# A change to a kernel

A Trainium2 kernel in Tile for eight cores. Each change is traced through the code before it is run; then its result is given, and at the end why.

## The inputs

From the reference program:

~~~python
D_MODEL = 1024
BATCH = 1
SEQ = 2048
DEPTH = 1
MIX_WIDTH = D_MODEL
ATT_WIDTH = MIX_WIDTH // 2
POOL_WIDTH = MIX_WIDTH - ATT_WIDTH
HEAD_DIM = 64
N_Q_HEADS = ATT_WIDTH // HEAD_DIM
N_KV_HEADS = 2
Q_PER_KV = N_Q_HEADS // N_KV_HEADS
KV_WIDTH = N_KV_HEADS * HEAD_DIM
Q_BLOCK = 128
GRID_W = 64
AXIS_ROPE_DIM = HEAD_DIM // 2
ROPE_THETA = 10000.0
POOL_WINDOWS = (2, 4, 8, 16)
N_POOL_GROUPS = len(POOL_WINDOWS)
POOL_GROUP_DIM = POOL_WIDTH // N_POOL_GROUPS
IN_PROJ_WIDTH = ATT_WIDTH + 2 * KV_WIDTH + POOL_WIDTH
D_FF = 2816
CONV_W = 3
N_MOD = 6
EPS = 1e-6
kernel_name = "hybrid_gqa_pool_convffn_adaln_block"
_drawn_inputs = setup_float32
def setup_float32(seed: int = 0) -> dict:
    key = jax.random.key(0)
    ks = jax.random.split(key, 16)
    f32 = jnp.float32
    nrm = lambda k, shape, s: jax.random.normal(k, shape, f32) * s
    return {
        "x": nrm(ks[0], (BATCH, SEQ, D_MODEL), 1.0),
        "c": nrm(ks[1], (BATCH, D_MODEL), 1.0),
        "w_ada": nrm(ks[2], (DEPTH, D_MODEL, N_MOD * D_MODEL), 0.5 * D_MODEL ** -0.5),
        "b_ada": nrm(ks[3], (DEPTH, N_MOD * D_MODEL), 0.01),
        "norm1_g": 1.0 + nrm(ks[4], (DEPTH, D_MODEL), 0.02),
        "w_in": nrm(ks[5], (DEPTH, D_MODEL, IN_PROJ_WIDTH), D_MODEL ** -0.5),
        "q_norm_g": 1.0 + nrm(ks[6], (DEPTH, HEAD_DIM), 0.02),
        "k_norm_g": 1.0 + nrm(ks[7], (DEPTH, HEAD_DIM), 0.02),
        "w_pool": nrm(ks[8], (DEPTH, N_POOL_GROUPS, POOL_GROUP_DIM, POOL_GROUP_DIM), POOL_GROUP_DIM ** -0.5),
        "pool_scale": 1.0 + nrm(ks[9], (DEPTH, POOL_WIDTH), 0.1),
        "w_out": nrm(ks[10], (DEPTH, MIX_WIDTH, D_MODEL), MIX_WIDTH ** -0.5),
        "norm2_g": 1.0 + nrm(ks[11], (DEPTH, D_MODEL), 0.02),
        "w_up": nrm(ks[12], (DEPTH, D_MODEL, 2 * D_FF), D_MODEL ** -0.5),
        "conv_w": nrm(ks[13], (DEPTH, CONV_W, 2 * D_FF), CONV_W ** -0.5),
        "conv_b": nrm(ks[14], (DEPTH, 2 * D_FF), 0.01),
        "w_down": nrm(ks[15], (DEPTH, D_FF, D_MODEL), D_FF ** -0.5),
    }
def setup_float32(seed=0):
    import zlib
    import numpy as np
    out = dict(_drawn_inputs(seed))
    spreads = {}
    factors = {'b_ada': 5.252,
     'norm1_g': 8.0,
     'q_norm_g': 8.0,
     'k_norm_g': 8.0,
     'pool_scale': 2.97,
     'norm2_g': 8.0,
     'conv_b': 34.441}
    for name, (base, spread) in spreads.items():
        noise = np.random.default_rng([zlib.crc32(name.encode()), seed]).standard_normal(out[name].shape)
        drawn = base * np.exp(spread * noise) if base else spread * noise
        out[name] = __import__('jax').numpy.asarray(drawn.astype(out[name].dtype))
    for name, factor in factors.items():
        out[name] = (out[name] * factor).astype(out[name].dtype)
    return out
def setup_inputs():
    return {k: jnp.asarray(v).astype(jnp.bfloat16) for k, v in setup_float32(0).items()}
~~~

## The kernel

This version passes the check below. Parts that the changes do not touch are left out, as marked.

~~~python
import numpy as np
import concourse.bass as bass
from concourse import mybir
from concourse.libnrt import PhysicalAddress, get_dma_mask_from_physical, logical_to_physical_core_id
F32 = mybir.dt.float32
BF = mybir.dt.bfloat16
FH = mybir.dt.float16
ACT = mybir.ActivationFunctionType
ALU = mybir.AluOpType
AX = mybir.AxisListType
NC = 8
T = 2048
D = 1024
TL = T // NC
KC = D // 128
DFF = 2816
MF = DFF // 128
EPS = 1e-6
GRP = [list(range(NC))]
WINS = (2, 4, 8, 16)
MA = 16
WARM = 20
MSC = 128.0
MSC2 = float(np.array([MSC, MSC], np.float16).view(np.float32)[0])
def input_shard_spec():
    sh = ("core_a", "core_b", "hbm")
    return {"c": (None, sh), "w_ada": (None, sh, None)}
def _table():
    t = np.arange(T)
    row = (t // 64).astype(np.float32)
    col = (t % 64).astype(np.float32)
    inv = (1.0 / (np.float32(10000.0) ** (np.arange(0, 32, 2, dtype=np.float32) / np.float32(32)))).astype(np.float32)
    ar, ac = row[:, None] * inv[None], col[:, None] * inv[None]
    cr, sr, cc, sc = np.cos(ar), np.sin(ar), np.cos(ac), np.sin(ac)
    rope = np.concatenate([cr, cr, cc, cc, -sr, sr, -sc, sc], axis=1).astype(np.float32)
    order = np.array(list(range(0, 64)) + list(range(192, 256)) + list(range(64, 192)))
    tab = np.zeros((NC, 128, 464), np.float32)
    for r in range(NC):
        tab[r, :, 0:128] = np.eye(128)
        tab[r, :, 128:256] = rope[r * TL + order[0:128]]
        tab[r, :, 256:384] = rope[r * TL + order[128:256]]
        for i in range(8):
            tab[r, :, 384 + i] = 1.0 if r * TL - 8 + i >= 0 else 0.0
            tab[r, :, 392 + i] = 1.0 if r * TL + TL + i < T else 0.0
        for g, w in enumerate(WINS):
            for i in range(16):
                q = r * TL + (i if i < 8 else TL - 16 + i)
                lo, hi = max(q - w // 2, 0), min(q + w // 2 - 1, T - 1)
                tab[r, :, 400 + g * 16 + i] = w / (hi - lo + 1)
    return tab.reshape(NC * 128, 464)
def kernel(tc, ins, outs):
# ... lines 52 to 54 left out
    sync_dep = mybir.DependencyInfo(mybir.DependencyClass.Sync, mybir.DependencyReason.DATA)
    def after(inst, prev):
        tc.add_manual_dep(inst.ins, prev.ins.name, sync_dep, reason="order of loads")
        return inst
    with (
        tc.sbuf_pool(name="c", bufs=1) as cp,
        tc.sbuf_pool(name="xw", bufs=1, reuse_waits="tile") as xp,
        tc.sbuf_pool(name="uw", bufs=1, reuse_waits="tile") as up_,
    ):
        pid = nc.sync.partition_id()
# ... lines 65 to 69 left out
        ep = ep_cm.__enter__()
        def banks(tag, n, bufs):
            return lambda name=tag, dt=F32: pp.tile([128, n * (512 if dt == F32 else 1024)], dt, name=name, tag=tag, bufs=bufs)
        psA, psB, psV, psT = banks("a", 2, 2), banks("b", 1, 2), banks("v", 1, 1), banks("t", 1, 1)
        mk = ep.tile([128, TL], FH, name="mk")
        mva = ep.tile([128, 2, 2, 65], BF, name="mva")
        KA = xp.tile([128, NC, 2, TL], FH, name="KA", offset=32768)
        VA = ep.tile([128, NC, 260], BF, name="VA")
        qA = [ep.tile([128, 4, 2, 128], FH, name=f"qA{t}") for t in range(2)]
        zt = [ep.tile([128, 128], FH, name=f"z{i}") for i in range(2)]
        hx = cp.tile([128, 10, 16], BF, name="hx")
        mhalf = cp.tile([128, 8], F32, name="mhalf")
        def constants():
            nc.vector.memset(mhalf[:], -0.5)
            nc.vector.memset(mva[:], 1.0)
            for t in range(2):
                nc.vector.memset(qA[t][64:128, :, 0, :], 0.0)
                nc.vector.memset(qA[t][0:64, :, 1, :], 0.0)
                nc.vector.memset(zt[t][:], 0.0)
                nc.vector.memset(hx[:, 9 * t, :], 0.0)
        x = ins["x"]
        one = cp.tile([128, 1], F32, name="one")
        nc.vector.memset(one[:], 1.0)
        warm = cp.tile([128, 1], F32, name="warm")
        nc.scalar.activation(warm[:], one[:], ACT.Exp)
        constants()
        c_sb = cp.tile([128, 1], BF, name="c_sb")
        nc.sync.dma_start(out=c_sb[:], in_=ins["c"][:, :].rearrange("o p -> p o"))
        wa = xp.tile([128, 6 * D], BF, name="wa", offset=0)
        nc.sync.dma_start(out=wa[:, 0 : 2 * D], in_=ins["w_ada"][0, :, 0 : 2 * D])
        xt = [cp.tile([128, D], BF, name=f"xt{i}") for i in range(2)]
        xh = cp.tile([16, D], BF, name="xh")
        tab = cp.tile([128, 464], F32, name="tab")
        base = nc.sync.snap(pid * TL)
        nc.sync.dma_start(out=xt[0][0:64, :], in_=x[0, bass.ds(base, 64), :])
        nc.sync.dma_start(out=xt[0][64:128, :], in_=x[0, bass.ds(base + 192, 64), :])
# ... lines 106 to 111 left out
        idf = tab[:, 0:128]
        rope = tab[:, 128:384].rearrange("p (t c) -> p t c", t=2)
        edge = tab[:, 384:464]
        r1 = cp.tile([68, 128], BF, name="r1")
        r2 = cp.tile([128, 128], BF, name="r2")
        r3 = cp.tile([48, 128], BF, name="r3")
        gqk = cp.tile([128, 2, 64], BF, name="gqk")
        cwr = ins["conv_w"][0].flatten().rearrange("(a b) -> a b", b=128)
        rows = lambda a: a.rearrange("(a b) -> a b", b=128)
# ... lines 121 to 126 left out
        wi = xp.tile([128, KC, 1280], BF, name="wi", offset=12288)
        wiv = ins["w_in"][0].rearrange("(k p) n -> p k n", p=128)
        nc.sync.dma_start(out=wi[:, :, 512:768], in_=wiv[:, :, 512:768])
        ce = cp.tile([128, 1], F32, name="ce")
        nc.scalar.activation(ce[:], c_sb[:], ACT.Exp, scale=-1.0)
        nc.vector.tensor_scalar(ce[:], ce[:], 1e38, 1.0, ALU.min, ALU.add)
        cr = cp.tile([128, 1], F32, name="cr")
        nc.vector.reciprocal(cr[:], ce[:])
        ca = cp.tile([128, 1], FH, name="ca")
# ... lines 136 to 138 left out
        idh = cp.tile([128, 128], FH, name="idh")
        nc.vector.tensor_copy(idh[:], idf)
        idb = cp.tile([128, 128], BF, name="idb")
        nc.vector.tensor_copy(idb[:], idf)
        sel = cp.tile([8, 8, 128], FH, name="sel")
        nc.gpsimd.tensor_copy(sel[:], idf[0:8, 0:8].unsqueeze(2).to_broadcast([8, 8, 128]))
        mods = cp.tile([128, 48], F32, name="mods")
        ptl = cp.tile([128, 48], F32, name="ptl")
        pta = [cp.tile([128, NC, 16], F32, name="pta0"), cp.tile([128, NC, 32], F32, name="pta1")]
        def ada_mm(i):
            lo, hi = ((0, 16), (16, 48))[i]
            ps = psV("ada")
            for t in range(lo, hi):
                nc.tensor.matmul(ps[:, t : t + 1], lhsT=wa[:, t * 128 : (t + 1) * 128], rhs=ca[:], start=True, stop=True)
            nc.vector.tensor_copy(ptl[:, lo:hi], ps[:, lo:hi])
        def ada_ag(i):
            lo, hi = ((0, 16), (16, 48))[i]
            with tc.collective(replica_groups=GRP, shared_outs=[pta[i][:]], sems=1) as cc:
                inc = cc.remote_dma_broadcast_einops(pta[i][:], ptl[:, lo:hi], remote_sem=cc.sems[0], repeat="R p f -> S p R f")
                trig = cc.last_trigger
                cc.wait_inc(cc.sems[0], inc, acquire=[pta[i][:]])
            return trig
        def ada_sum(i):
            lo, hi = ((0, 16), (16, 48))[i]
            nc.vector.tensor_reduce(mods[:, lo:hi], pta[i][:].rearrange("p r t -> p t r"), AX.X, ALU.add)
            nc.vector.tensor_add(mods[:, lo:hi], mods[:, lo:hi], cols[:, lo:hi])
        cols = cp.tile([128, 68], F32, name="cols")
        cwc = cp.tile([128, 176], F32, name="cwc")
        pst = psT("rt", BF)
        nc.tensor.transpose(pst[:, 0:68], r1[:, :], idb[0:68, 0:68])
        nc.vector.tensor_copy(cols[:], pst[:, 0:68])
        ada_mm(0)
        trig = ada_ag(0)
        ada_sum(0)
        for o in (0, 256):
            after(nc.sync.dma_start(out=wi[:, :, o : o + 256], in_=wiv[:, :, o : o + 256]), trig)
        after(nc.sync.dma_start(out=wa[:, 2 * D : 6 * D], in_=ins["w_ada"][0, :, 2 * D : 6 * D]), trig)
        for o in (768, 1024):
            after(nc.sync.dma_start(out=wi[:, :, o : o + 256], in_=wiv[:, :, o : o + 256]), trig)
        wpl = cp.tile([128, 4, 128], BF, name="wpl")
        after(nc.sync.dma_start(out=wpl[:], in_=ins["w_pool"][0].rearrange("g c d -> c g d")), trig)
        n1, n2 = cols[:, 48:56], cols[:, 56:64]
        psc, cvb = cols[:, 64:68], cwc[:, 132:176]
        a1 = cp.tile([128, 8], F32, name="a1")
        nc.vector.scalar_tensor_tensor(a1[:], mods[:, 8:16], 1.0, n1, ALU.add, ALU.mult)
        b1 = mods[:, 0:8]
        if True:
            def rstd_of(ms, name, w=1, parts=128):
                r = ep.tile([128, w], F32, name=name)
                nc.vector.tensor_scalar(r[0:parts], ms, EPS, None, ALU.add)
                nc.gpsimd.tensor_tensor(r[0:parts], r[0:parts], mhalf[0:parts, 0:w], ALU.pow)
                return r
            hT = up_.tile([128, KC, 272], FH, name="hT", offset=49152)
# ... lines 192 to 194 left out
            for i, (xx, p) in enumerate(((xt[0], 128), (xt[1], 128), (xh, 16))):
                ms = ep.tile([128, 1], F32, name=f"ms{i}")
                sq = ep.tile([128, D], BF, name="sq", bufs=1, tag="sq")
                nc.scalar.activation(sq[0:p], xx[0:p, :], ACT.Square, scale=1.0 / 32, accum_out=ms[0:p])
                r = rstd_of(ms[0:p], f"n1_{i}", 1, p)
                xn = ep.tile([128, D], FH, name="xn", bufs=2 if i < 2 else 1, tag="xn" if i < 2 else "xnh")
# ... lines 201 to 205 left out
            hraw = ep.tile([128, KC, 16], F32, name="hraw")
            nc.vector.tensor_copy(hraw[:], psh[:].rearrange("p (k c) -> p k c", k=KC)[:, :, 0:16])
            wps = psA("warm")
            for i in range(WARM):
                nc.tensor.matmul(wps[:, 0:256], lhsT=idh[:], rhs=xn0[:, 0:256], start=True, stop=True)
            rg = cp.tile([128, 2, 2, 2, 64], F32, name="rg")
            gf = cp.tile([128, 2, 64], F32, name="gf")
            nc.gpsimd.tensor_copy(gf[:, 1, :], gqk[:, 1, :])
            nc.gpsimd.tensor_scalar(gf[:, 0, :], gqk[:, 0, :], 0.125, 0.0, ALU.mult, ALU.add)
            for z in (1, 0):
                for t in range(2):
# ... lines 217 to 220 left out
                    for b in range(2):
                        nc.gpsimd.tensor_mul(ov[:, :, b, :], sv[:, :, b, :], gv[:, :, 1 - b, :])
            def rope_of(ps, nh, t, z, t1, t2):
                pv = ps.rearrange("p (h d) -> p h d", d=64)
                t1v = t1.rearrange("p (h d) -> p h d", d=64)
                nc.vector.tensor_mul(t1v, pv, rg[:, t, z, 0, :].unsqueeze(1).to_broadcast([128, nh, 64]))
                p5 = ps.rearrange("p (h a b i) -> p h a b i", a=2, b=2, i=16)
                o5 = t2.rearrange("p (h a b i) -> p h a b i", a=2, b=2, i=16)
                s5 = rg[:, t, z, 1, :].rearrange("p (a b i) -> p a b i", a=2, b=2)
                for b in range(2):
                    nc.vector.tensor_mul(
                        o5[:, :, :, b, :], p5[:, :, :, 1 - b, :],
                        s5[:, :, b, :].unsqueeze(1).to_broadcast([128, nh, 2, 16]),
                    )
                nc.vector.tensor_add(t1, t1, t2)
            def mean_sq(ps, nh, name):
                sq = ep.tile([128, 512], F32, name="rsq", bufs=1, tag="rsq")
                nc.scalar.activation(sq[:, 0 : nh * 64], ps, ACT.Square, scale=0.125)
                ss = ep.tile([128, nh], F32, name=name)
                nc.vector.tensor_reduce(ss[:], sq[:, 0 : nh * 64].rearrange("p (h d) -> p h d", d=64), AX.X, ALU.add)
                return rstd_of(ss[:], name + "r", nh)
            qp = [ep.tile([128, 512], FH, name=f"qp{t}") for t in range(2)]
            kr = ep.tile([128, 2, 128], FH, name="kr")
            kt1 = ep.tile([128, 2, 128], F32, name="kt1")
            kt2 = ep.tile([128, 2, 128], F32, name="kt2")
            ksq = ep.tile([128, 2, 128], F32, name="ksq")
            kss = ep.tile([128, 4], F32, name="kss")
            def q_mm(t):
                ps = psA("q")[:, 0:512]
                for k in range(KC):
                    nc.tensor.matmul(ps, lhsT=hT[:, k, t * 128 : (t + 1) * 128], rhs=wi[:, k, 0:512], start=k == 0, stop=k == KC - 1)
                return ps
            def q_rope(t, ps):
                r = mean_sq(ps, 8, f"q{t}")
                t1 = ep.tile([128, 512], F32, name="rt1", bufs=1, tag="rt1")
                t2 = ep.tile([128, 512], F32, name="rt2", bufs=1, tag="rt2")
                rope_of(ps, 8, t, 0, t1[:], t2[:])
                nc.vector.tensor_mul(
                    qp[t][:].rearrange("p (j g d) -> p j g d", g=2, d=64), t1[:].rearrange("p (g j d) -> p j g d", g=2, d=64),
                    r[:].rearrange("p (g j) -> p j g", g=2).unsqueeze(3).to_broadcast([128, 4, 2, 64]),
                )
            def q_T(t):
                pt = psT("qT", FH)
                for j in range(4):
                    nc.tensor.transpose(pt[:, j * 128 : (j + 1) * 128], qp[t][:, j * 128 : (j + 1) * 128], idh[:])
                ptv = pt[:, 0:512].rearrange("p (j c) -> p j c", j=4)
                nc.scalar.copy(qA[t][0:64, :, 0, :], ptv[0:64])
                nc.vector.tensor_copy(qA[t][64:128, :, 1, :], ptv[64:128])
            ORDERED = {mybir.EngineType.PE, mybir.EngineType.Activation, mybir.EngineType.DVE}
            with tc.manual_schedule(engines=ORDERED):
# ... lines 271 to 294 left out
                for t in range(2):
                    nc.tensor.transpose(pt[:, t * 128 : (t + 1) * 128], kr[:, t, :], idh[:])
                nc.vector.tensor_copy(mk[:], pt[:, 0:256])
                q_rope(0, q0)
                ada_mm(1)
                q_T(0)
            with tc.collective(replica_groups=GRP, shared_outs=[KA[:], VA[:]], sems=2) as cc:
                i1 = cc.remote_dma_broadcast_einops(KA[0:64, :, 0, :], mk[0:64, :], remote_sem=cc.sems[0], repeat="R p f -> S p R f")
                i1 += cc.remote_dma_broadcast_einops(KA[64:128, :, 1, :], mk[64:128, :], remote_sem=cc.sems[0], repeat="R p f -> S p R f")
                i2 = cc.remote_dma_broadcast_einops(VA[:], mva[:].rearrange("p t g d -> p (t g d)"), remote_sem=cc.sems[1], repeat="R p f -> S p R f")
                cc.wait_inc(cc.sems[0], i1, acquire=[KA[:]])
                cc.wait_inc(cc.sems[1], i2, acquire=[VA[:]])
            trig = ada_ag(1)
            chain = [trig] * 3
            def load(o, i):
                d = after(nc.sync.dma_start(out=o, in_=i), chain[-3])
                chain.append(d)
            ht = ep.tile([128, KC, 16], F32, name="ht")
            def halo_h():
                nc.vector.tensor_mul(ht[:], hraw[:], a1[:].unsqueeze(2).to_broadcast([128, KC, 16]))
                nc.vector.tensor_add(hT[:, :, 256:272], ht[:], b1.unsqueeze(2).to_broadcast([128, KC, 16]))
            att = [ep.tile([128, 8, 64], BF, name=f"att{t}") for t in range(2)]
            units = [(t, j) for t in range(2) for j in range(4)]
            mxs = {}
            def scores(c):
                u, ch = divmod(c, 4)
                t, j = units[u]
                if ch == 0:
                    mxs[u] = ep.tile([128, 4, 2], F32, name="mx", bufs=2, tag="mx")
                ps = psA("s")[:].rearrange("p (g n) -> p g n", g=2)
                for g in range(2):
                    p = slice(64 * g, 64 * g + 64)
                    nc.tensor.matmul(ps[:, 1 - g, :], lhsT=qA[t][p, j, g, :], rhs=KA[p, 2 * ch : 2 * ch + 2, g, :], start=True, stop=True)
                nc.vector.tensor_reduce(mxs[u][:, ch, :], ps, AX.X, ALU.max)
            def row_max(u):
                m2 = ep.tile([128, 2], F32, name="m2", bufs=2, tag="m2")
                nc.vector.tensor_reduce(m2[:], mxs[u][:].rearrange("p c g -> p g c"), AX.X, ALU.max)
                nc.vector.tensor_scalar(zt[u % 2][:].rearrange("p (a b) -> p a b", a=2)[:, :, 0], m2[:], -1.0 / MSC, None, ALU.mult)
            def max_rows(u):
                t, j = units[u]
                pz = psT("zT", FH)
                nc.tensor.transpose(pz[:, 0:128], zt[u % 2][:], idh[:])
                nc.scalar.copy(qA[t][64:128, j, 0, :], pz[64:128, 0:128])
                nc.scalar.copy(qA[t][0:64, j, 1, :], pz[0:64, 0:128])
            def probs(u, kp):
                t, j = units[u]
                st = psB("st")
                for i in range(4):
                    kk, g = i // 2, i % 2
                    nc.tensor.matmul(
                        st[:, i * 128 : (i + 1) * 128], lhsT=KA[:, kp, g, kk * 128 : (kk + 1) * 128], rhs=qA[t][:, j, g, :],
                        start=True, stop=True,
                    )
                pe = ep.tile([128, 512], BF, name="pe", tag="pe", bufs=5)
                nc.scalar.activation(pe[:], st[:], ACT.Exp)
                return pe
            def values(kp, pe, pv):
                for i in range(4):
                    kk, g = i // 2, i % 2
                    nc.tensor.matmul(
                        pv[:, g * 65 : g * 65 + 65], lhsT=pe[:, i * 128 : (i + 1) * 128],
                        rhs=VA[:, kp, kk * 130 + g * 65 : kk * 130 + g * 65 + 65],
                        start=kp == 0 and i == 0, stop=kp == 7 and i >= 2, skip_group_check=True,
                    )
            def normalise(u, pv):
                t, j = units[u]
                pvv = pv[:, 0:130].rearrange("p (g d) -> p g d", g=2)
                rs = ep.tile([128, 2], F32, name="rs", bufs=2, tag="rs")
                nc.vector.reciprocal(rs[:], pvv[:, :, 64])
                nc.vector.tensor_mul(
                    att[t][:].rearrange("p (g j) d -> p g j d", g=2)[:, :, j, :], pvv[:, :, 0:64],
                    rs[:].unsqueeze(2).to_broadcast([128, 2, 64]),
                )
            up = up_.tile([128, 4, 272], F32, name="up", offset=57344)
            pooled = up_.tile([128, 4, TL], BF, name="pooled", offset=61696)
            catT = [ep.tile([128, KC, 128], BF, name=f"catT{t}") for t in range(2)]
            ends = lambda a: a.rearrange("p (a b) -> p a b", b=64)[:, 0:4:3, :]
            def pool_group(g):
                ps = psB("pool")
                for k in range(KC):
                    nc.tensor.matmul(ps[:, 0:272], lhsT=wi[:, k, 768 + g * 128 : 896 + g * 128], rhs=hT[:, k, :], start=k == 0, stop=k == KC - 1)
                u = up[:, g, :]
                nc.scalar.copy(ends(u[:, 8:264]), ps[:, 0:128].rearrange("p (a b) -> p a b", b=64))
                nc.scalar.copy(u[:, 72:200], ps[:, 128:256])
                nc.scalar.copy(u.rearrange("p (a b) -> p a b", b=8)[:, 0:34:33, :], ps[:, 256:272].rearrange("p (a b) -> p a b", b=8))
            wss = [up_.tile([128, 272], F32, name=f"ws{i}", offset=53504 + i * 1088) for i in range(3)]
            def pool_sums(g):
                u = up[:, g, :]
                ue = u.rearrange("p (a b) -> p a b", b=8)[:, 0:34:33, :]
                nc.gpsimd.tensor_mul(ue, ue, edge[:, 0:16].rearrange("p (a b) -> p a b", b=8))
                w = WINS[g]
                s, n, h = u, 272, 1
                while h < w:
                    d = wss[[1, 2, 4, 8].index(h) % 3]
                    nc.gpsimd.tensor_add(d[:, 0 : n - h], s[:, 0 : n - h], s[:, h:n])
                    s, n, h = d, n - h, h * 2
                o = 8 - w // 2
                eg = edge[:, 16 + g * 16 : 32 + g * 16]
                nc.gpsimd.tensor_mul(s[:, o : o + 8], s[:, o : o + 8], eg[:, 0:8])
                nc.gpsimd.tensor_mul(s[:, o + 248 : o + 256], s[:, o + 248 : o + 256], eg[:, 8:16])
                nc.gpsimd.tensor_scalar(s[:, o : o + 256], s[:, o : o + 256], 1.0 / w, 0.0, ALU.mult, ALU.add)
                nc.gpsimd.tensor_sub(pooled[:, g, :], s[:, o : o + 256], u[:, 8:264])
            def pool_mix(g):
                ps2 = psT("pmix", F32)
                nc.tensor.matmul(ps2[:, 0:256], lhsT=wpl[:, g, :], rhs=pooled[:, g, :], start=True, stop=True)
                sc = psc[:, g : g + 1]
                nc.scalar.mul(catT[0][:, 4 + g, :].rearrange("p (a b) -> p a b", b=64), ends(ps2[:, 0:256]), sc)
                nc.scalar.mul(catT[1][:, 4 + g, :], ps2[:, 64:192], sc)
            def conv_cols():
                pc = psT("ct", BF)
                nc.tensor.transpose(pc[:, 0:128], r2[:, :], idb[:])
                nc.tensor.transpose(pc[:, 128:176], r3[:, :], idb[0:48, 0:48])
                nc.scalar.copy(cwc[:], pc[:, 0:176])
            a2 = ep.tile([128, 8], F32, name="a2")
            b2 = mods[:, 24:32]
            gb = [ep.tile([128, D], FH, name="g1bc"), cp.tile([128, D], FH, name="g2bc")]
            g1b, g2b = gb
            gc = [ep.tile([128, 8], FH, name=f"gc{i}") for i in range(2)]
            gr = ep.tile([8, 2, 128], FH, name="gr")
            def gates():
                nc.vector.scalar_tensor_tensor(a2[:], mods[:, 32:40], 1.0, n2, ALU.add, ALU.mult)
                for i, o in ((0, 16), (1, 40)):
                    nc.vector.tensor_copy(gc[i][:], mods[:, o : o + 8])
            def gates_T():
                pg = psT("gT", FH)
                for i in range(2):
                    nc.tensor.transpose(pg[0:8, i * 128 : (i + 1) * 128], gc[i][:], idh[:])
                nc.scalar.copy(gr[:], pg[0:8, 0:256].rearrange("p (i c) -> p i c", i=2))
            def gate_bc(i, n):
                ps = psT("gbc", F32)
                for k in range(4):
                    nc.tensor.matmul(ps[:, k * 128 : (k + 1) * 128], lhsT=sel[:, n * 4 + k, :], rhs=gr[:, i, :], start=True, stop=True)
                nc.scalar.copy(gb[i][:, n * 512 : (n + 1) * 512], ps[:])
            x1 = [cp.tile([128, D], F32, name=f"x1_{t}") for t in range(2)]
            h2T = cp.tile([128, KC, 258], BF, name="h2T")
            hm = ep.tile([128, 16], BF, name="hm")
            def att_cols(t, ks):
                af = att[t][:].rearrange("p h d -> p (h d)")
                pt = psT("attT", BF)
                for i, k in enumerate(ks):
                    nc.tensor.transpose(pt[:, i * 128 : (i + 1) * 128], af[:, k * 128 : (k + 1) * 128], idb[:])
                for i, k in enumerate(ks):
                    nc.scalar.copy(catT[t][:, k, :], pt[:, i * 128 : (i + 1) * 128])
            def mix_part(t, n, ps, ks, last):
                for k in ks:
                    nc.tensor.matmul(ps, lhsT=catT[t][:, k, :], rhs=wo[:, k, n * 512 : (n + 1) * 512], start=False, stop=last and k == ks[-1])
            def fold_gate():
                for k in (4, 5, 6, 7, 0, 1, 2, 3):
                    nc.gpsimd.tensor_mul(wo[:, k, :], wo[:, k, :], g1b[:])
            def mix_x(t, n, ps):
                nc.tensor.matmul(ps, lhsT=idb[:], rhs=xt[t][:, n * 512 : (n + 1) * 512], start=True, stop=False)
            def residual(t, n, ps):
                sl = slice(n * 512, (n + 1) * 512)
                if n == 0:
                    n2r[t] = ep.tile([128, 2], F32, name=f"s2_{t}")
                sq = ep.tile([128, 512], BF, name="sq2", bufs=2, tag="sq2")
                nc.scalar.activation(sq[:], ps, ACT.Square, scale=1.0 / 32, accum_out=n2r[t][:, n : n + 1])
                nc.vector.tensor_copy(x1[t][:, sl], ps)
            n2r = {}
            def norm2_rstd(t):
                ss = n2r[t]
                s1 = ep.tile([128, 1], F32, name=f"s3_{t}")
                nc.vector.tensor_add(s1[:], ss[:, 0:1], ss[:, 1:2])
                n2r[t] = rstd_of(s1[:], f"n2_{t}")
            def norm2_xn(t):
                xn = ep.tile([128, D], FH, name="xn", bufs=2, tag="xn")
                for n in range(2):
                    sl = slice(n * 512, (n + 1) * 512)
                    if n == 0 or t == 0:
                        nc.vector.tensor_scalar(xn[:, sl], x1[t][:, sl], n2r[t][:], None, ALU.mult)
                    else:
                        nc.scalar.mul(xn[:, sl], x1[t][:, sl], n2r[t][:])
                n2r[t] = xn
            def norm2_T(t):
                xn = n2r[t]
                pts = [psT("h2T", FH), psV("h2T", FH) if t == 1 else None]
                pts[1] = pts[1] or pts[0]
                hk = lambda k: pts[k // 4][:, k * 128 : (k + 1) * 128]
                for k in range(KC):
                    nc.tensor.transpose(hk(k), xn[:, k * 128 : (k + 1) * 128], idh[:])
                n2r[t] = hk
            def norm2_out(t, ks):
                for k in ks:
                    s = n2r[t](k)
                    if t == 0:
                        o = h2T[:, k, 1:257].rearrange("p (a b) -> p a b", b=64)[:, 0:4:3, :]
                        nc.vector.tensor_scalar(o, s.rearrange("p (a b) -> p a b", b=64), a2[:, k : k + 1], b2[:, k : k + 1], ALU.mult, ALU.add)
                    elif k >= 4:
                        nc.scalar.activation(h2T[:, k, 65:193], s, ACT.Identity, scale=a2[:, k : k + 1], bias=b2[:, k : k + 1])
                    else:
                        nc.vector.tensor_scalar(h2T[:, k, 65:193], s, a2[:, k : k + 1], b2[:, k : k + 1], ALU.mult, ALU.add)
            def halo():
                nc.vector.tensor_copy(hm[:, 0:8], h2T[:, :, 1])
                nc.vector.tensor_copy(hm[:, 8:16], h2T[:, :, 256])
                with tc.collective(replica_groups=GRP, shared_outs=[hx[:]], sems=1) as cc:
                    inc = cc.remote_dma_broadcast_einops(hx[:, 1:9, :], hm[:], remote_sem=cc.sems[0], repeat="R p f -> S p R f")
                    cc.wait_inc(cc.sems[0], inc, acquire=[hx[:]])
            def halo_in():
                nc.vector.tensor_copy(h2T[:, :, 0], hx[:, bass.ds(pid_v, 1), 8:16].rearrange("p o k -> p (o k)"))
                nc.vector.tensor_copy(h2T[:, :, 257], hx[:, bass.ds(pid_v + 2, 1), 0:8].rearrange("p o k -> p (o k)"))
            mix = {}
            plan = {}
            def at(slot, f, *args):
                plan.setdefault(slot, []).append((f, args))
            def mix_start(t, n):
                if t == 0:
                    mix[t, n] = psT("mix", F32)[:]
                elif n == 0:
                    m = psA("mix")
                    mix[1, 0], mix[1, 1] = m[:, 0:512], m[:, 512:1024]
            at(4, q_T, 1)
            for i, g in enumerate(range(4)):
                at((14, 16, 18, 19)[i], pool_mix, g)
            at(6, gates)
            at(7, gates_T)
            for i in range(4):
# ... lines 511 to 532 left out
            with tc.manual_schedule(engines=ORDERED):
                halo_h()
                q_rope(1, q_mm(1))
                pool_group(0)
                pool_group(1)
                scores(0)
                scores(1)
                for g in (2, 3):
                    pool_group(g)
                    scores(g)
                for g in range(4):
                    pool_sums(g)
# ... lines 545 to 547 left out
                wo = cp.tile([128, KC, D], BF, name="wo")
# ... lines 549 to 552 left out
                wua = [up_.tile([128, KC, 2, 256], BF, name=f"wua{i}", offset=i * 8192) for i in range(MA // 2)]
# ... lines 554 to 557 left out
                wd0 = xp.tile([128, 16, D], BF, name="wd0", offset=0)
# ... lines 559 to 566 left out
                def pv_step(s2):
                    u2, kp2 = divmod(s2, 8)
                    if kp2 == 0:
                        pvs[u2] = psV("pv")
                    values(kp2, pes.pop(s2), pvs[u2])
# ... lines 572 to 590 left out
                for n in range(2):
                    mix_part(1, n, mix[1, n], (1, 3), True)
                    residual(1, n, mix[1, n])
                norm2_rstd(1)
# ... lines 595 to 600 left out
        with tc.sbuf_pool(name="late", bufs=1, reuse_waits="tile") as lp, tc.psum_pool(name="ps2", bufs=1, reuse_waits="tile") as p2:
            wub = lp.tile([128, KC, 2, (MF - MA) * 128], BF, name="wub")
            for z in range(2):
                nc.sync.dma_start(out=wub[:, :, z, :], in_=wuv[:, :, z, MA * 128 :])
            wd1 = xp.tile([128, 6, D], BF, name="wd1", offset=32768)
            nc.sync.dma_start(out=wd1[:], in_=wdv[:, 16:22, :])
            wds = [wd0[:, k, :] for k in range(16)] + [wd1[:, k, :] for k in range(6)]
            aT = lp.tile([128, MF, TL], BF, name="aT")
            for m in range(MF):
                pss = [p2.tile([128, 512], F32, name="u", tag="u", bufs=8) for _ in range(2)]
                res = []
                for z, f in enumerate((m, MF + m)):
# ... lines 613 to 616 left out
                    t0 = lp.tile([128, TL], F32, name="t0", tag="t0", bufs=2)
# ... lines 618 to 620 left out
                    t2 = lp.tile([128, TL], F32 if z == 0 else BF, name="t2", tag=f"t2{z}", bufs=3)
                    nc.vector.scalar_tensor_tensor(t2[:], ps[:, 2:258], cw(2), t0[:], ALU.mult, ALU.add)
                    res.append(t2)
                sg = lp.tile([128, TL], BF, name="sg", tag="sg", bufs=3)
# ... lines 625 to 628 left out
            evs = [up_.tile([128, NC, w], BF, name=f"ev{i}", offset=i * 8192) for i, (t, c0, w) in enumerate(pieces)]
            ov = out[0].rearrange("(r s) d -> s r d", s=TL)
            with tc.collective(replica_groups=GRP, shared_outs=[e[:] for e in evs], sems=len(pieces)) as cc:
                for i, (t, c0, w) in enumerate(pieces):
                    ps = p2.tile([128, 512], F32, name="dn", tag="u", bufs=8)
# ... lines 634 to 636 left out
                    to = lp.tile([128, 512], F32, name="to", bufs=2, tag="to")
                    nc.vector.tensor_mul(to[:, 0:w], ps[:, 0:w], g2b[:, sl])
                    ob = lp.tile([128, w], BF, name=f"ob{i}")
                    nc.vector.tensor_add(ob[:], to[:, 0:w], x1[t][:, sl])
                    ev = evs[i]
                    for arm in tc.SwitchCoreId([mybir.EngineType.Pool, mybir.EngineType.SP], n=128):
# ... lines 643 to 650 left out
                        else:
# ... lines 652 to 654 left out
                            )
                            cc.wait_entry_barrier(synchronizes=[ev[:]])
                            cc.wait_inc(cc.sems[i], inc, acquire=[ev[:]])
                            sp = ((0, 64, 0), (64, 128, 192)) if t == 0 else ((0, 128, 64),)
                            for p0, p1, s0 in sp:
# ... lines 660 to 662 left out
~~~

## The check

Each version is built for the chip and then run in the instruction-level simulator with its race detector on. The run must end, and the outputs must be finite and agree with the reference within bounds. A version can fail by a data race, a semaphore race, a deadlock, NaN or inf, wrong values, a read of memory that it has not written, or a refusal by the build. The simulator fills memory that was never written with NaN and refuses most reads of bytes that still belong to an earlier tile. Tile gives a tile its slot at its first write; tiles of one tag take their slots in the order in which the code first writes them, while other ready work may be reordered; a deadlock over slots is found when the kernel is built.

## Change 1, to the kernel above

~~~diff
--- before.py
+++ after.py
@@ -19,12 +19,13 @@
 GRP = [list(range(NC))]
 WINS = (2, 4, 8, 16)
 MA = 16
-WARM = 20
+WARM = 18
 MSC = 128.0
 MSC2 = float(np.array([MSC, MSC], np.float16).view(np.float32)[0])
 def input_shard_spec():
     sh = ("core_a", "core_b", "hbm")
     return {"c": (None, sh), "w_ada": (None, sh, None)}
+ORDER = list(range(0, 64)) + list(range(192, 256)) + list(range(64, 192))
 def _table():
     t = np.arange(T)
     row = (t // 64).astype(np.float32)
@@ -33,25 +34,34 @@
     ar, ac = row[:, None] * inv[None], col[:, None] * inv[None]
     cr, sr, cc, sc = np.cos(ar), np.sin(ar), np.cos(ac), np.sin(ac)
     rope = np.concatenate([cr, cr, cc, cc, -sr, sr, -sc, sc], axis=1).astype(np.float32)
-    order = np.array(list(range(0, 64)) + list(range(192, 256)) + list(range(64, 192)))
-    tab = np.zeros((NC, 128, 464), np.float32)
+    order = np.array(ORDER)
+    tab = np.zeros((NC, 128, 384), np.float32)
     for r in range(NC):
         tab[r, :, 0:128] = np.eye(128)
         tab[r, :, 128:256] = rope[r * TL + order[0:128]]
         tab[r, :, 256:384] = rope[r * TL + order[128:256]]
-        for i in range(8):
-            tab[r, :, 384 + i] = 1.0 if r * TL - 8 + i >= 0 else 0.0
-            tab[r, :, 392 + i] = 1.0 if r * TL + TL + i < T else 0.0
+    return tab.reshape(NC * 128, 384)
+def _bands():
+    rows = ORDER + list(range(-8, 0)) + list(range(TL, TL + 8))
+    m = np.zeros((NC, 272, 4, TL), np.float32)
+    for r in range(NC):
+        src = r * TL + np.array(rows)
         for g, w in enumerate(WINS):
-            for i in range(16):
-                q = r * TL + (i if i < 8 else TL - 16 + i)
+            for i, q in enumerate(ORDER):
+                q += r * TL
                 lo, hi = max(q - w // 2, 0), min(q + w // 2 - 1, T - 1)
-                tab[r, :, 400 + g * 16 + i] = w / (hi - lo + 1)
-    return tab.reshape(NC * 128, 464)
+                m[r, (src >= lo) & (src <= hi), g, i] = 1.0 / (hi - lo + 1)
+                m[r, src == q, g, i] -= 1.0
+    m = m.astype(np.float16).reshape(NC, 272, 4 * TL)
+    body = m[:, 0:256].reshape(NC, 2, 128, 4 * TL).transpose(0, 2, 1, 3).reshape(NC * 128, 2 * 4 * TL)
+    return np.ascontiguousarray(body), np.ascontiguousarray(m[:, 256:].reshape(NC * 16, 4 * TL))
 def kernel(tc, ins, outs):
     nc = tc.nc
     out = outs[0]
     tab_d = nc.inline_tensor(_table(), name="const_tab")
+    bands, bands_h = _bands()
+    band_d = nc.inline_tensor(bands, name="const_band")
+    bandh_d = nc.inline_tensor(bands_h, name="const_band_h")
     sync_dep = mybir.DependencyInfo(mybir.DependencyClass.Sync, mybir.DependencyReason.DATA)
     def after(inst, prev):
         tc.add_manual_dep(inst.ins, prev.ins.name, sync_dep, reason="order of loads")
@@ -99,7 +109,7 @@
         nc.sync.dma_start(out=wa[:, 0 : 2 * D], in_=ins["w_ada"][0, :, 0 : 2 * D])
         xt = [cp.tile([128, D], BF, name=f"xt{i}") for i in range(2)]
         xh = cp.tile([16, D], BF, name="xh")
-        tab = cp.tile([128, 464], F32, name="tab")
+        tab = cp.tile([128, 384], F32, name="tab")
         base = nc.sync.snap(pid * TL)
         nc.sync.dma_start(out=xt[0][0:64, :], in_=x[0, bass.ds(base, 64), :])
         nc.sync.dma_start(out=xt[0][64:128, :], in_=x[0, bass.ds(base + 192, 64), :])
@@ -111,7 +121,6 @@
         nc.scalar.dma_start(out=xh[8:16, :], in_=x[0, bass.ds(hr, 8), :])
         idf = tab[:, 0:128]
         rope = tab[:, 128:384].rearrange("p (t c) -> p t c", t=2)
-        edge = tab[:, 384:464]
         r1 = cp.tile([68, 128], BF, name="r1")
         r2 = cp.tile([128, 128], BF, name="r2")
         r3 = cp.tile([48, 128], BF, name="r3")
@@ -150,7 +159,7 @@
             ps = psV("ada")
             for t in range(lo, hi):
                 nc.tensor.matmul(ps[:, t : t + 1], lhsT=wa[:, t * 128 : (t + 1) * 128], rhs=ca[:], start=True, stop=True)
-            nc.vector.tensor_copy(ptl[:, lo:hi], ps[:, lo:hi])
+            (nc.vector.tensor_copy if i == 0 else nc.scalar.copy)(ptl[:, lo:hi], ps[:, lo:hi])
         def ada_ag(i):
             lo, hi = ((0, 16), (16, 48))[i]
             with tc.collective(replica_groups=GRP, shared_outs=[pta[i][:]], sems=1) as cc:
@@ -168,6 +177,9 @@
         nc.tensor.transpose(pst[:, 0:68], r1[:, :], idb[0:68, 0:68])
         nc.vector.tensor_copy(cols[:], pst[:, 0:68])
         ada_mm(0)
+        wps = psA("warm")
+        for i in range(WARM):
+            nc.tensor.matmul(wps[:, 0:256], lhsT=wa[:, 0:128], rhs=wa[:, 0:256], start=True, stop=True)
         trig = ada_ag(0)
         ada_sum(0)
         for o in (0, 256):
@@ -175,6 +187,10 @@
         after(nc.sync.dma_start(out=wa[:, 2 * D : 6 * D], in_=ins["w_ada"][0, :, 2 * D : 6 * D]), trig)
         for o in (768, 1024):
             after(nc.sync.dma_start(out=wi[:, :, o : o + 256], in_=wiv[:, :, o : o + 256]), trig)
+        band = up_.tile([128, 2, 4, TL], FH, name="band", offset=57344)
+        bandh = up_.tile([16, 4, TL], FH, name="bandh", offset=61440)
+        after(nc.sync.dma_start(out=band[:], in_=band_d[bass.ds(nc.sync.snap(pid * 128), 128), :].rearrange("p (t g q) -> p t g q", t=2, g=4)), trig)
+        after(nc.sync.dma_start(out=bandh[:], in_=bandh_d[bass.ds(nc.sync.snap(pid * 16), 16), :].rearrange("p (g q) -> p g q", g=4)), trig)
         wpl = cp.tile([128, 4, 128], BF, name="wpl")
         after(nc.sync.dma_start(out=wpl[:], in_=ins["w_pool"][0].rearrange("g c d -> c g d")), trig)
         n1, n2 = cols[:, 48:56], cols[:, 56:64]
@@ -206,7 +222,7 @@
             hraw = ep.tile([128, KC, 16], F32, name="hraw")
             nc.vector.tensor_copy(hraw[:], psh[:].rearrange("p (k c) -> p k c", k=KC)[:, :, 0:16])
             wps = psA("warm")
-            for i in range(WARM):
+            for i in range(WARM // 2):
                 nc.tensor.matmul(wps[:, 0:256], lhsT=idh[:], rhs=xn0[:, 0:256], start=True, stop=True)
             rg = cp.tile([128, 2, 2, 2, 64], F32, name="rg")
             gf = cp.tile([128, 2, 64], F32, name="gf")
@@ -220,19 +236,19 @@
                     ov = rg[:, t, z, 1, :].rearrange("p (a b i) -> p a b i", a=2, b=2)
                     for b in range(2):
                         nc.gpsimd.tensor_mul(ov[:, :, b, :], sv[:, :, b, :], gv[:, :, 1 - b, :])
-            def rope_of(ps, nh, t, z, t1, t2):
+            def rope_of(ps, nh, t, z, t1, t2, eng=nc.vector):
                 pv = ps.rearrange("p (h d) -> p h d", d=64)
                 t1v = t1.rearrange("p (h d) -> p h d", d=64)
-                nc.vector.tensor_mul(t1v, pv, rg[:, t, z, 0, :].unsqueeze(1).to_broadcast([128, nh, 64]))
+                eng.tensor_mul(t1v, pv, rg[:, t, z, 0, :].unsqueeze(1).to_broadcast([128, nh, 64]))
                 p5 = ps.rearrange("p (h a b i) -> p h a b i", a=2, b=2, i=16)
                 o5 = t2.rearrange("p (h a b i) -> p h a b i", a=2, b=2, i=16)
                 s5 = rg[:, t, z, 1, :].rearrange("p (a b i) -> p a b i", a=2, b=2)
                 for b in range(2):
-                    nc.vector.tensor_mul(
+                    eng.tensor_mul(
                         o5[:, :, :, b, :], p5[:, :, :, 1 - b, :],
                         s5[:, :, b, :].unsqueeze(1).to_broadcast([128, nh, 2, 16]),
                     )
-                nc.vector.tensor_add(t1, t1, t2)
+                eng.tensor_add(t1, t1, t2)
             def mean_sq(ps, nh, name):
                 sq = ep.tile([128, 512], F32, name="rsq", bufs=1, tag="rsq")
                 nc.scalar.activation(sq[:, 0 : nh * 64], ps, ACT.Square, scale=0.125)
@@ -256,6 +272,17 @@
                 t2 = ep.tile([128, 512], F32, name="rt2", bufs=1, tag="rt2")
                 rope_of(ps, 8, t, 0, t1[:], t2[:])
                 nc.vector.tensor_mul(
+                    qp[t][:].rearrange("p (j g d) -> p j g d", g=2, d=64), t1[:].rearrange("p (g j d) -> p j g d", g=2, d=64),
+                    r[:].rearrange("p (g j) -> p j g", g=2).unsqueeze(3).to_broadcast([128, 4, 2, 64]),
+                )
+            def q_rope_pool(t, ps):
+                r = mean_sq(ps, 8, f"q{t}")
+                q = ep.tile([128, 512], F32, name="q_sb")
+                nc.scalar.copy(q[:], ps)
+                t1 = ep.tile([128, 512], F32, name="pt1")
+                t2 = ep.tile([128, 512], F32, name="pt2")
+                rope_of(q[:], 8, t, 0, t1[:], t2[:], nc.gpsimd)
+                nc.gpsimd.tensor_mul(
                     qp[t][:].rearrange("p (j g d) -> p j g d", g=2, d=64), t1[:].rearrange("p (g j d) -> p j g d", g=2, d=64),
                     r[:].rearrange("p (g j) -> p j g", g=2).unsqueeze(3).to_broadcast([128, 4, 2, 64]),
                 )
@@ -295,16 +322,21 @@
                 for t in range(2):
                     nc.tensor.transpose(pt[:, t * 128 : (t + 1) * 128], kr[:, t, :], idh[:])
                 nc.vector.tensor_copy(mk[:], pt[:, 0:256])
+            cc_cm = tc.collective(replica_groups=GRP, shared_outs=[KA[:], VA[:], pta[1][:]], sems=3)
+            cc = cc_cm.__enter__()
+            i1 = cc.remote_dma_broadcast_einops(KA[0:64, :, 0, :], mk[0:64, :], remote_sem=cc.sems[0], repeat="R p f -> S p R f")
+            i1 += cc.remote_dma_broadcast_einops(KA[64:128, :, 1, :], mk[64:128, :], remote_sem=cc.sems[0], repeat="R p f -> S p R f")
+            i2 = cc.remote_dma_broadcast_einops(VA[:], mva[:].rearrange("p t g d -> p (t g d)"), remote_sem=cc.sems[1], repeat="R p f -> S p R f")
+            with tc.manual_schedule(engines=ORDERED):
+                ada_mm(1)
                 q_rope(0, q0)
-                ada_mm(1)
                 q_T(0)
-            with tc.collective(replica_groups=GRP, shared_outs=[KA[:], VA[:]], sems=2) as cc:
-                i1 = cc.remote_dma_broadcast_einops(KA[0:64, :, 0, :], mk[0:64, :], remote_sem=cc.sems[0], repeat="R p f -> S p R f")
-                i1 += cc.remote_dma_broadcast_einops(KA[64:128, :, 1, :], mk[64:128, :], remote_sem=cc.sems[0], repeat="R p f -> S p R f")
-                i2 = cc.remote_dma_broadcast_einops(VA[:], mva[:].rearrange("p t g d -> p (t g d)"), remote_sem=cc.sems[1], repeat="R p f -> S p R f")
-                cc.wait_inc(cc.sems[0], i1, acquire=[KA[:]])
-                cc.wait_inc(cc.sems[1], i2, acquire=[VA[:]])
-            trig = ada_ag(1)
+            i3 = cc.remote_dma_broadcast_einops(pta[1][:], ptl[:, 16:48], remote_sem=cc.sems[2], repeat="R p f -> S p R f")
+            trig = cc.last_trigger
+            cc.wait_inc(cc.sems[0], i1, acquire=[KA[:]])
+            cc.wait_inc(cc.sems[1], i2, acquire=[VA[:]])
+            cc.wait_inc(cc.sems[2], i3, acquire=[pta[1][:]])
+            cc_cm.__exit__(None, None, None)
             chain = [trig] * 3
             def load(o, i):
                 d = after(nc.sync.dma_start(out=o, in_=i), chain[-3])
@@ -365,41 +397,33 @@
                     att[t][:].rearrange("p (g j) d -> p g j d", g=2)[:, :, j, :], pvv[:, :, 0:64],
                     rs[:].unsqueeze(2).to_broadcast([128, 2, 64]),
                 )
-            up = up_.tile([128, 4, 272], F32, name="up", offset=57344)
-            pooled = up_.tile([128, 4, TL], BF, name="pooled", offset=61696)
-            catT = [ep.tile([128, KC, 128], BF, name=f"catT{t}") for t in range(2)]
-            ends = lambda a: a.rearrange("p (a b) -> p a b", b=64)[:, 0:4:3, :]
-            def pool_group(g):
-                ps = psB("pool")
+            ut = [up_.tile([128, 512], FH, name=f"ut{i}", offset=53504 + i * 1024) for i in range(3)]
+            pooled = up_.tile([128, 4, TL], BF, name="pooled", offset=63488)
+            cat = ep.tile([128, 2, KC, 128], BF, name="cat")
+            catT = [cat[:, t] for t in range(2)]
+            def pool_in(t):
+                p, c0 = (128, t * 128) if t < 2 else (16, 256)
+                ps = psA("u")
                 for k in range(KC):
-                    nc.tensor.matmul(ps[:, 0:272], lhsT=wi[:, k, 768 + g * 128 : 896 + g * 128], rhs=hT[:, k, :], start=k == 0, stop=k == KC - 1)
-                u = up[:, g, :]
-                nc.scalar.copy(ends(u[:, 8:264]), ps[:, 0:128].rearrange("p (a b) -> p a b", b=64))
-                nc.scalar.copy(u[:, 72:200], ps[:, 128:256])
-                nc.scalar.copy(u.rearrange("p (a b) -> p a b", b=8)[:, 0:34:33, :], ps[:, 256:272].rearrange("p (a b) -> p a b", b=8))
-            wss = [up_.tile([128, 272], F32, name=f"ws{i}", offset=53504 + i * 1088) for i in range(3)]
-            def pool_sums(g):
-                u = up[:, g, :]
-                ue = u.rearrange("p (a b) -> p a b", b=8)[:, 0:34:33, :]
-                nc.gpsimd.tensor_mul(ue, ue, edge[:, 0:16].rearrange("p (a b) -> p a b", b=8))
-                w = WINS[g]
-                s, n, h = u, 272, 1
-                while h < w:
-                    d = wss[[1, 2, 4, 8].index(h) % 3]
-                    nc.gpsimd.tensor_add(d[:, 0 : n - h], s[:, 0 : n - h], s[:, h:n])
-                    s, n, h = d, n - h, h * 2
-                o = 8 - w // 2
-                eg = edge[:, 16 + g * 16 : 32 + g * 16]
-                nc.gpsimd.tensor_mul(s[:, o : o + 8], s[:, o : o + 8], eg[:, 0:8])
-                nc.gpsimd.tensor_mul(s[:, o + 248 : o + 256], s[:, o + 248 : o + 256], eg[:, 8:16])
-                nc.gpsimd.tensor_scalar(s[:, o : o + 256], s[:, o : o + 256], 1.0 / w, 0.0, ALU.mult, ALU.add)
-                nc.gpsimd.tensor_sub(pooled[:, g, :], s[:, o : o + 256], u[:, 8:264])
-            def pool_mix(g):
-                ps2 = psT("pmix", F32)
-                nc.tensor.matmul(ps2[:, 0:256], lhsT=wpl[:, g, :], rhs=pooled[:, g, :], start=True, stop=True)
-                sc = psc[:, g : g + 1]
-                nc.scalar.mul(catT[0][:, 4 + g, :].rearrange("p (a b) -> p a b", b=64), ends(ps2[:, 0:256]), sc)
-                nc.scalar.mul(catT[1][:, 4 + g, :], ps2[:, 64:192], sc)
+                    nc.tensor.matmul(ps[0:p, 0:512], lhsT=hT[:, k, c0 : c0 + p], rhs=wi[:, k, 768:1280], start=k == 0, stop=k == KC - 1)
+                nc.scalar.copy(ut[t][0:p, :], ps[0:p, 0:512])
+            def pool_sums(h):
+                ps = psT("sums", F32)
+                for i in range(2):
+                    g = 2 * h + i
+                    for t in range(3):
+                        p = 128 if t < 2 else 16
+                        rhs = band[:, t, g, :] if t < 2 else bandh[:, g, :]
+                        nc.tensor.matmul(ps[:, i * 256 : (i + 1) * 256], lhsT=ut[t][0:p, g * 128 : (g + 1) * 128], rhs=rhs, start=t == 0, stop=t == 2)
+                nc.scalar.copy(pooled[:, 2 * h : 2 * h + 2, :], ps[:].rearrange("p (g q) -> p g q", g=2))
+            def pool_mix(h):
+                ps = psT("pmix", F32)
+                for i in range(2):
+                    g = 2 * h + i
+                    nc.tensor.matmul(ps[:, i * 256 : (i + 1) * 256], lhsT=wpl[:, g, :], rhs=pooled[:, g, :], start=True, stop=True)
+                for i in range(2):
+                    g = 2 * h + i
+                    nc.scalar.mul(cat[:, :, 4 + g, :], ps[:, i * 256 : (i + 1) * 256].rearrange("p (t q) -> p t q", t=2), psc[:, g : g + 1])
             def conv_cols():
                 pc = psT("ct", BF)
                 nc.tensor.transpose(pc[:, 0:128], r2[:, :], idb[:])
@@ -499,12 +523,11 @@
             def mix_start(t, n):
                 if t == 0:
                     mix[t, n] = psT("mix", F32)[:]
-                elif n == 0:
-                    m = psA("mix")
-                    mix[1, 0], mix[1, 1] = m[:, 0:512], m[:, 512:1024]
-            at(4, q_T, 1)
-            for i, g in enumerate(range(4)):
-                at((14, 16, 18, 19)[i], pool_mix, g)
+                else:
+                    mix[t, n] = psA("mix")[:, 0:512]
+            at(14, q_T, 1)
+            for h in range(2):
+                at((16, 18)[h], pool_mix, h)
             at(6, gates)
             at(7, gates_T)
             for i in range(4):
@@ -532,16 +555,17 @@
                     at(58 + 2 * i + n, lambda n, ks: mix_part(1, n, mix[1, n], ks, False), n, ks)
             with tc.manual_schedule(engines=ORDERED):
                 halo_h()
-                q_rope(1, q_mm(1))
-                pool_group(0)
-                pool_group(1)
+                q1 = q_mm(1)
+                q_rope_pool(1, q1)
+                pool_in(0)
+                pool_in(1)
                 scores(0)
                 scores(1)
-                for g in (2, 3):
-                    pool_group(g)
-                    scores(g)
-                for g in range(4):
-                    pool_sums(g)
+                pool_in(2)
+                scores(2)
+                pool_sums(0)
+                pool_sums(1)
+                scores(3)
                 load(r2[:, :], cwr[0:128, :])
                 load(r3[0:4, :], cwr[128:132, :])
                 load(r3[4:48, :], rows(ins["conv_b"][0, :]))
@@ -590,6 +614,7 @@
                 att_cols(1, (1, 3))
                 for n in range(2):
                     mix_part(1, n, mix[1, n], (1, 3), True)
+                for n in range(2):
                     residual(1, n, mix[1, n])
                 norm2_rstd(1)
                 norm2_xn(1)
@@ -605,6 +630,7 @@
             wd1 = xp.tile([128, 6, D], BF, name="wd1", offset=32768)
             nc.sync.dma_start(out=wd1[:], in_=wdv[:, 16:22, :])
             wds = [wd0[:, k, :] for k in range(16)] + [wd1[:, k, :] for k in range(6)]
+            ends = lambda a: a.rearrange("p (a b) -> p a b", b=64)[:, 0:4:3, :]
             aT = lp.tile([128, MF, TL], BF, name="aT")
             for m in range(MF):
                 pss = [p2.tile([128, 512], F32, name="u", tag="u", bufs=8) for _ in range(2)]
~~~

### Trace

1. The diff, hunk by hunk.
- Constants: `WARM` 20 to 18. `ORDER` becomes global. `_table` shrinks to 384 columns. `_bands` builds fp16 matrices, body [1024, 2048] and halo [128, 1024].
- `tab` is [128, 384] and `edge` is gone.
- `ada_mm(1)` evacuates PSUM by ScalarE instead of VectorE.
- There is an early `psA("warm")` burst on `wa`, and the later burst is halved.
- `band` and `bandh` are loaded into `up_` at 57344 and 61440.
- `rope_of` takes an engine. `q_rope_pool` adds `q_sb`, `pt1` and `pt2`.
- One collective with `sems=3` replaces two, entered and left by hand.
- `ut`, `pooled`, `cat`, `pool_in`, `pool_sums` and `pool_mix` are new or rewritten on psA and psT.
- `mix_start` takes two psA tiles. `q_T(1)` moves to slot 14 and `pool_mix` to slots 16 and 18.
- The opening schedule changes, the last residual loop is split, and `ends` moves late.

2. `_bands`. For core 0, group 1 (w=4), q=0: lo=0 and hi=1, so tokens 0 and 1 get 1/2 and token 0 then loses 1. The old path summed tokens -2..1 with the halo zeroed, times w/(hi-lo+1)=2, over 4, minus u, which gives the same weights. For a middle q=100: lo=98 and hi=101, each 1/4. For core 7, q=2047: hi clips to 2047, and source rows 2048 and up stay 0. The values fit fp16 at the required precision.

3. Do the row and column orders agree? `rows` is `ORDER`, then -8..-1, then 256..263. `xt[0]` holds tokens 0..63 and 192..255, and hT columns 256..271 are the halo. Output column i is `ORDER[i]`, so columns 0..127 are tile 0. `cat[:, :, 4 + g, :]` with `"p (t q) -> p t q"` puts them in `catT[0]`, where the old `ends(...)` put them. The body reshape (8,2,128,1024) transposed to (8,128,2,1024) matches `"p (t g q)"` on row `pid * 128 + p`. The orders agree.

4. Offsets in `up_`. hT is 49152 + 8·272·2 = 53504. `ut` takes 3·1024 up to 56576. `band` is 57344 + 4096 = 61440, `bandh` adds 2048 to reach 63488, and `pooled` adds 2048 to reach 65536. No live pair overlaps. `wua[6]` (49152..57344) and `wua[7]` (57344..65536) reuse these bytes. Tile's release of each old tile holds those loads until the last `pool_sums` and `pool_mix`, at slot 18 at the latest, so no cycle is visible.

5. `pool_in`. For t=0, lhsT is hT [128,128] and rhs is wi [128,512], giving 512 fp32, one bank. For t=2, lhsT has 16 columns, so `ps[0:16]` is written and `ut[2][0:16]` copied. `pool_sums` reads `ut[2][0:16]` with `bandh` on 16 partitions, so the unwritten rows 16..127 are never read.

6. Accumulation in `pool_sums`: i=0 runs its three matmuls with start at t=0, then i=1 starts in the same bank. The Trainium skill's PSUM page says the first matmul's flag clears written-bits but not data, over the whole bank. Group 0 is already complete, so its 256 columns survive. The third matmul (K=16) adds where its own group set the bits. `pool_mix` has single-matmul groups.

7. psT has one buffer. `pool_sums(0)` is evacuated by ScalarE before `pool_sums(1)` writes; both queues follow code order and ScalarE needs nothing later. psA has two: q1, u0, u1 (after q1's Square and copy), then scores(0) after u0's copy. Each reader follows directly, with no ring of waits.

8. `q_rope_pool` on GpSimd: could it touch PSUM? `nc.scalar.copy(q[:], ps)` moves the data to SBUF, and `rope_of(q[:], ...)` reads only q, `rg`, `pt1` and `pt2`. `r` is SBUF too. `qp[1]` is then read by `q_T(1)` at slot 14. The first scores of t=1 are c=16. Six chunks are issued up front, and units of eight slots need c=16 before slot 32. The slot list for scores is left out, but a steady two-slot pace puts it near 20.

9. The early warm burst reads `wa[:, 0:256]`, which the first DMA wrote; the later DMA writes from column 2048. Nothing reads its PSUM output. Its tile is released after the last matmul.

10. The collective. `KA`, `VA` and `pta[1]` each have their own semaphore: i1 on sems[0], i2 on sems[1], i3 on sems[2]. The source `ptl[:, 16:48]` is written by the ScalarE copy in `ada_mm(1)` before the third send. All three waits follow all sends, so none of these sends stands behind one of these waits. `pta[1]` has no earlier use, and `ada_sum(1)` acquires it through `cc.wait_inc`. The block between sends does not need KA or VA.

11. `mix_start`: mix[1,0] and mix[1,1] now hold both psA buffers until `residual`. Would a later scores call starve? The last chunks, c=28..31, must precede unit 7's probabilities at about slot 56, and the mix parts begin at 58. The exact slot of the start is in left-out lines. The old `elif n == 0` implies that n=1 is also called.

12. SBUF space: q_sb, pt1 and pt2 add 6144 bytes to `ep`. Visible sums: `cp` 48900, `ep` 53200, `xp` 45056 (wd1's end), `up_` 65536, together 212692 against about 208 KiB. That leaves at most 300 bytes before padding of small tiles. Rounding each visible tile up to 32 bytes adds about 700 and would pass the limit by about 400. The late phase was already about 212200 before the change, so the packing is known to run near the limit. Pool lines and some tiles are left out, so the total cannot be finished. This remains the one open suspicion.

13. `ends` is defined before the late pieces that need it; its earlier printed uses are gone. The split residual loop only moves reads after both closing matmuls.

14. Forecast: numerics, offsets, PSUM groups and semaphores close. The riskiest new accesses are the `pool_sums` chains sharing a bank, closed by `start=t == 0` with group 0 already finished. A space refusal is possible by a few hundred bytes but does not follow from the printed lines. The version is expected to pass.

Verdict before the run: it passes the check (chance of passing: 64 in 100).

### Result

The version was refused by the build.

~~~text
ValueError: Not enough space for pool "early" with 52.46875 kb per partition, max_allocated=0 in MemoryType.SB. There was 51.90625 kb per partition left
Pool allocated at kernel.py:99
~~~

## Trying a fix

Step 12 left this open: `early` (`ep`) needs 52.46875 kb, 51.90625 remain, 576 bytes short, after `q_sb`, `pt1` and `pt2` added 6144 bytes. A repair must free 576; `pt1` can take `rt1`'s slot, since `t1` has the same shape and its last read, in `q_rope(0)`, comes earlier in code order.

~~~diff
--- before.py
+++ after.py
@@ -280,5 +280,5 @@
                 q = ep.tile([128, 512], F32, name="q_sb")
                 nc.scalar.copy(q[:], ps)
-                t1 = ep.tile([128, 512], F32, name="pt1")
+                t1 = ep.tile([128, 512], F32, name="pt1", bufs=1, tag="rt1")
                 t2 = ep.tile([128, 512], F32, name="pt2")
                 rope_of(q[:], 8, t, 0, t1[:], t2[:], nc.gpsimd)
~~~

Sharing the slot frees 2048 bytes, so `early` fits with 1472 to spare. The first GpSimd write then waits for the VectorE multiply that fills `qp[0]`; that multiply needs nothing from `q_rope_pool`, so no cycle arises. What remains is a fault that the refusal hid, most likely the two `psA` tiles of `mix_start` against late scores, or the hand-entered collective, both resting partly on left-out lines. Chance of passing: 83 in 100.

The patched version passed the check.

The pass confirms that `early` now fits and that the refusal hid no fault that the check finds; the patched version was not run on a chip. The patch cures the fault: 2048 bytes are really shared. It gives up the chance for GpSimd to write `pt1` before VectorE has filled `qp[0]`. `pt2` could take `rt2`'s slot likewise. The forecast's remaining risks rested partly on left-out lines, as it said.

## Why change 1 failed

Tiles of one tag share their `bufs` slots, while a tile under a new name, given neither `tag=` nor `offset=`, has a tag, and so bytes, of its own. Before the change both `q_rope` calls used the same `rt1` and `rt2` slots with `bufs=1`, and 5248 bytes were spare. The change grows the need by 5824 net, since the narrower `tab` returns 320. The build refuses the failing version, so no program exists and nothing reaches a chip.

The trace in hindsight. Step 12 reached the right sum and then discarded it. It found that rounding tiles up to 32 bytes "would pass the limit by about 400", yet closed with "the total cannot be finished". Recounted with padding, the printed tiles give 53696 in `ep`, 49088 in `cp`, 45056 in `xp` and 65536 in `up_`: 213376, which is 384 over 212992, the Trainium skill's approximate 208 KiB usable. Tiles in left-out lines can only add to that, so the unfinished total was already a refusal.

The comfort that "The late phase was already about 212200" was false support: `lp` is a different pool, and a tight fit there shows nothing about `ep`. Step 14 then let "does not follow from the printed lines" stand against step 12's own arithmetic.

Step 8 is true of PSUM as far as it goes: for `pt1` and `pt2` it asked only whether they lie in SBUF.

To carry over. When a change adds scratch tiles under new names to a pool near the SBUF limit, add up in padded bytes every pool that is open at the same time, taking the highest end where tiles are placed by offset; if the printed tiles alone exceed the limit, left-out tiles cannot rescue the version.
